# Two-layer transformer step for one prompt and eight sample tokens

A Trainium2 kernel in Tile, and a series of changes to it. Each change is traced through the code, then its result is given.

The kernel keeps the activations feature-major in eight `xT` tiles of 512 prompt and 8 sample columns and runs feed-forward, mixer and cross-attention blocks over them. Most of the large fp32 matrix products are each made of three float32r products of high and low parts, and most feed-forward units use a seven-product scheme (`Seven`) in place of eight block products. Weights stream by DMA into `wraw` tiles and are split or combined on VectorE and ScalarE ahead of the TensorE work. Matmul results go to paired-bank PSUM tiles of tag `ps`, are scaled by the norm's `_rstd` on VectorE and split again for the next product. Tile orders the work through data dependencies, through the slots of each tag and through the code's `tc.issue_after` edges.

## The inputs

The reference program's inputs, by name, type and shape:

~~~text
x_prompt: float32 [1, 512, 1024]
x_sample: float32 [8, 1, 1024]
state_conv_a: float32 [1, 8, 30, 512]
state_conv_b: float32 [1, 8, 3, 512]
state_lru: float32 [1, 8, 512]
cache_k: float32 [1, 80, 128, 8, 128]
cache_v: float32 [1, 80, 128, 8, 128]
cache_mem_k: float32 [2, 8, 256, 4, 256]
cache_mem_v: float32 [2, 8, 256, 4, 256]
page_table: int32 [8, 8]
mem_prompt: float32 [1, 256, 1024]
ffn1_g: float32 [2, 1024]
ffn1_w_in: float32 [2, 1024, 5632]
ffn1_w_out: float32 [2, 2816, 1024]
mix_g: float32 [2, 1024]
even_w_in: float32 [1, 1024, 2048]
conv_a_w: float32 [1, 31, 512]
conv_a_b: float32 [1, 512]
conv_a_ln_g: float32 [1, 512]
conv_a_ln_b: float32 [1, 512]
conv_b_w: float32 [1, 4, 512]
conv_b_b: float32 [1, 512]
lru_w_a: float32 [1, 8, 64, 64]
lru_b_a: float32 [1, 512]
lru_w_x: float32 [1, 8, 64, 64]
lru_b_x: float32 [1, 512]
lru_lambda: float32 [1, 512]
even_w_out: float32 [1, 1024, 1024]
attn_w_in: float32 [1, 1024, 3072]
lam_q1: float32 [1, 64]
lam_k1: float32 [1, 64]
lam_q2: float32 [1, 64]
lam_k2: float32 [1, 64]
attn_subln_g: float32 [1, 128]
attn_w_out: float32 [1, 1024, 1024]
xattn_g: float32 [2, 1024]
xattn_w_q: float32 [2, 1024, 1024]
xattn_w_kv: float32 [2, 1024, 2048]
xattn_w_out: float32 [2, 1024, 1024]
ffn2_g: float32 [2, 1024]
ffn2_w_in: float32 [2, 1024, 5632]
ffn2_w_out: float32 [2, 2816, 1024]
final_g: float32 [1024]
~~~

## The kernel

This version passes the check below. Parts that the changes do not touch are left out, as marked.

~~~python
import math
from contextlib import ExitStack
import concourse.bass as bass
import concourse.tile as tile
from concourse import mybir
from concourse.masks import make_identity
F32 = mybir.dt.float32
R32 = mybir.dt.float32r
BF16 = mybir.dt.bfloat16
I32 = mybir.dt.int32
AF = mybir.ActivationFunctionType
OP = mybir.AluOpType
AX = mybir.AxisListType
P = 128
D = 1024
KT = 8
T = 512
NS = 8
TT = T + NS
FF = 2816
FT = FF // P
EPS = 1e-6
NEG = -1e30
W_A = 31
WB = 2
TB = 4
AB = 16
PGB0, PGB, PRB = 6, 2, 1
PGX, PGL = 2, 7
# ... lines 30 to 32 left out
C_V = 0.8
C_K, C_L, C_T = 1.15, 0.9, 1.0
C_XK0, C_XK1, C_XV0, C_XV1 = 0.4, 0.4, 0.8, 0.6
R_M = 1.0
KV1_EARLY = 2
MIX = 0.6
X1, X2 = (5.3, 4.0), (2.0, 2.0)
F1, F2 = 2.0, 0.7
LAM_INIT = 0.8 - 0.6 * math.exp(-0.3 * 1)
def f32(ap):
    return ap.bitcast(F32)
def halves(ap, n):
    return ap.rearrange("p (s n) -> p s n", s=2, n=n)
class Weights:
    def __init__(self, nc, raw_pool, split_pool, plan, ahead_raw=4, ahead_split=2):
        self.nc, self.raw_pool, self.split_pool, self.plan = nc, raw_pool, split_pool, plan
        self.ahead_raw, self.ahead_split = ahead_raw, ahead_split
        self.raw, self.parts = {}, {}
        self.n_raw = self.n_split = self.at = 0
    def _load(self, i):
        src, nk = self.plan[i][1:3]
        t = self.raw_pool.tile([P, KT, P], F32, name="wraw", tag="wraw")
        self.nc.sync.dma_start(t[:, :nk, :], src)
        self.raw[i] = t
    def _split(self, i):
# ... lines 58 to 62 left out
        hi = self.split_pool.tile([P, KT, P], R32, name="whi", tag="whi")
        lo = self.split_pool.tile([P, KT, P], R32, name="wlo", tag="wlo")
# ... lines 65 to 67 left out
    def load(self):
        while self.n_raw < min(len(self.plan), self.at + 1 + self.ahead_raw):
            self._load(self.n_raw)
            self.n_raw += 1
    def prime(self, ahead=None):
        self.load()
        while self.n_split < min(len(self.plan), self.at + 1 + (self.ahead_split if ahead is None else ahead)):
            self._split(self.n_split)
            self.n_split += 1
    def next(self, key, ahead=None):
        assert self.plan[self.at][0] == key, (self.plan[self.at][0], key)
        self.prime(ahead)
        hl = self.parts.pop(self.at)
        self.at += 1
        return hl
class Background:
    def __init__(self):
        self.gens, self.rate, self.budget, self.busy = [], 0.0, 0.0, False
    def add(self, gen):
        self.gens.append(gen)
    def step(self):
        self.busy = True
        c = None
        while self.gens and c is None:
            try:
                c = next(self.gens[0])
            except StopIteration:
                self.gens.pop(0)
        self.busy = False
        return c
# ... lines 98 to 110 left out
    def drain(self):
        while self.step() is not None:
            pass
class Filler:
    def __init__(self):
        self.gens, self.credit = [], 0.0
    def add(self, gen):
        self.gens.append(gen)
    def one(self):
        while self.gens:
            try:
# ... lines 122 to 125 left out
    def fill(self, us):
        self.credit += us
        while self.credit > 0:
            c = self.one()
            if c is None:
                self.credit = 0.0
                return
            self.credit -= c
    def until(self, cond):
        while not cond():
            assert self.one() is not None
    def all(self):
        while self.one() is not None:
            pass
def build(tc, a, outs):
    nc = tc.nc
    (o_yp, o_ys, o_pca, o_pcb, o_plru, o_pk, o_pv, o_pmk, o_pmv,
     o_sca, o_scb, o_slru, o_sk, o_sv) = outs
    ctx = ExitStack()
    V, S, G, PE = nc.vector, nc.scalar, nc.gpsimd, nc.tensor
    bg = Background()
    cst = ctx.enter_context(tc.tile_pool(name="cst", bufs=1))
    res = ctx.enter_context(tc.tile_pool(name="res", bufs=1))
    acts = ctx.enter_context(tc.tile_pool(name="acts", bufs=AB))
    wrawp = ctx.enter_context(tc.tile_pool(name="wrawp", bufs=4))
    wspl = ctx.enter_context(tc.tile_pool(name="wspl", bufs=WB))
    psp = ctx.enter_context(tc.tile_pool(name="psp", bufs=4, space=bass.MemoryType.PSUM))
    drp = ctx.enter_context(tc.tile_pool(name="drp", bufs=1, space=bass.MemoryType.DRAM))
    tmp = ctx.enter_context(tc.tile_pool(name="tmp", bufs=TB))
    def ps():
        return psp.tile([P, 2, 512], F32, name="ps", tag="ps")
    def t2(name="t2"):
        return tmp.tile([P, TT], F32, name=name, tag="t2")
    plan = []
    def wsrc(w, r0, nk, c0):
        return w[r0:r0 + nk * P, c0:c0 + P].rearrange("(k p) c -> p k c", p=P)
    def unit(key, w, r0, nk, c0, whole=False):
        plan.append((key, wsrc(w, r0, nk, c0), nk, whole))
    CHUNKS = [(0, 8), (8, 8), (16, 6)]
    CHUNKS_LAST = [(16, 6), (0, 8), (8, 8)]
    PLAIN = {"f1_0": (0, 1, 2, 8, 16), "f2_0": (0, 1, 2, 8, 16), "f1_1": (0, 8, 16)}
    LAG = 2
    def plan_ffn(tag, win, wout, chunks=CHUNKS, plain=None):
        for f0, nf in chunks:
            for f in range(f0, f0 + nf):
                whole = plain is not None and f not in plain
                unit((tag, "g", f), win, 0, KT, f * P, whole)
                unit((tag, "u", f), win, 0, KT, FF + f * P, whole)
            for o in range(KT):
                unit((tag, "o", f0, o), wout, f0 * P, nf, o * P)
    def plan_sq(tag, w, n=KT, o0=0, whole=False):
        for o in range(o0, n):
            unit((tag, o), w, 0, KT, o * P, whole)
# ... lines 179 to 205 left out
    ident = cst.tile([P, P], F32, name="ident")
    make_identity(nc, ident)
    ones = cst.tile([P, P], F32, name="ones")
    V.memset(ones, 1.0)
    eps_t = cst.tile([P, 1], F32, name="eps_t")
    V.memset(eps_t, EPS)
    xT = [res.tile([P, TT], F32, name=f"x{k}") for k in range(KT)]
    gains = cst.tile([P, 72], F32, name="gains")
    prmB = cst.tile([P, 45], F32, name="prmB")
    cw = cst.tile([P, W_A, 4], F32, name="cw")
    h0T = cst.tile([P, NS, 4], F32, name="h0T")
    def gcol(which, l, k):
        base = {"ffn1": 0, "mix": 16, "xattn": 32, "ffn2": 48, "final": 64}[which]
        c = base + l * 8 + k
        return gains[:, c:c + 1]
# ... lines 221 to 229 left out
    class Norm:
        def __init__(self, which, l, hilo=True, seven=None):
            self.which, self.l, self.hilo, self.seven = which, l, hilo, seven
            self.act, self.done = [], set()
            self.ss = res.tile([P, TT], F32, name="ssum", tag="ssum", bufs=1)
            self._rstd = res.tile([P, TT], F32, name="rstd", tag="rstd", bufs=1)
        def tile_(self, k, c0=0, c1=TT):
            self.parts(k, c0, c1)
            self.square(k, c0, c1)
            if self.seven and k % 2:
                for _ in self.seven.operands(self, k // 2):
                    pass
        def parts(self, k, c0=0, c1=TT):
            x = xT[k][:, c0:c1]
            if self.hilo:
                if len(self.act) == k:
                    self.act.append((acts.tile([P, TT], R32, name="ah", tag="ah"),
                                     acts.tile([P, TT], R32, name="al", tag="al")))
                ah, al = self.act[k]
                g = gcol(self.which, self.l, k)
                S.activation(ah[:, c0:c1], x, AF.Copy, scale=g)
                V.scalar_tensor_tensor(al[:, c0:c1], x, g, f32(ah[:, c0:c1]), op0=OP.mult, op1=OP.subtract)
        def square(self, k, c0=0, c1=TT):
            x = xT[k][:, c0:c1]
            if k == 0:
                S.activation(self.ss[:, c0:c1], x, AF.Square)
            else:
                sq = t2("sq")
                S.activation(sq[:, c0:c1], x, AF.Square)
                V.tensor_add(self.ss[:, c0:c1], self.ss[:, c0:c1], sq[:, c0:c1])
        def rstd(self, c0=0, c1=TT):
            if (c0, c1) not in self.done and (0, TT) not in self.done:
                todo = [r for r in ((0, T), (T, TT)) if r not in self.done and c0 <= r[0] and r[1] <= c1]
                if len(todo) == 2:
                    todo = [(0, TT)]
                for r in todo:
                    self._finish(*r)
                    self.done.add(r)
                self.done.add((c0, c1))
            return self._rstd[:, c0:c1]
        def _finish(self, c0, c1):
            n = (c1 - c0) // 2
            p = ps()
            for s in range(2):
                PE.matmul(p[:, s, :n], ones, self.ss[:, c0 + s * n:c0 + (s + 1) * n], start=True, stop=True)
            sd = t2("sd")
            S.activation(halves(sd[:, c0:c1], n), p[:, :, :n], AF.Ln, bias=eps_t, scale=1.0 / D)
            S.activation(self._rstd[:, c0:c1], sd[:, c0:c1], AF.Exp, scale=-0.5)
    H2 = TT // 2
    def mmq(p, hl, act, j, n, first, last):
        hi, lo = hl
        ah, al = act
        for m, (w, x) in enumerate(((hi, ah), (hi, al), (lo, ah))):
            for s in range(2):
                PE.matmul(p[:, s, :n], w[:, j, :], x[:, s * n:(s + 1) * n],
                          start=first and m == 0, stop=last and m == 2)
        us = 6 * n / 2340.0
        bg.tick(us)
        return us
    def mm3(p, hl, act, n, ks=None):
        ks = list(range(len(act)) if ks is None else ks)
        for j, k in enumerate(ks):
            mmq(p, hl, act[k], k, n, j == 0, j == len(ks) - 1)
    def mm3_gen(p, hl, act, n):
        for k in range(len(act)):
            yield mmq(p, hl, act[k], k, n, k == 0, k == len(act) - 1)
    def new_pair():
        return (acts.tile([P, TT], R32, name="ah", tag="ah"), acts.tile([P, TT], R32, name="al", tag="al"))
    def split(src, c0=0, c1=TT):
        hi, lo = new_pair()
        S.copy(hi[:, c0:c1], src[:, c0:c1])
        V.tensor_sub(lo[:, c0:c1], src[:, c0:c1], f32(hi[:, c0:c1]))
        return hi, lo
    split_act = []
    def split_psum(p, n):
        hi, lo = new_pair()
        split_act.append(S.copy(halves(hi[:, :2 * n], n), p[:, :, :n]))
        V.tensor_sub(halves(lo[:, :2 * n], n), p[:, :, :n], halves(f32(hi[:, :2 * n]), n))
        return hi, lo
    def scaled(p, rstd, name, out=None):
        n = rstd.shape[-1] // 2
        t = t2(name) if out is None else out
        V.tensor_mul(halves(t[:, :2 * n], n), p[:, :, :n], halves(rstd, n))
        return t
    class Seven:
        def __init__(self, pool):
            self.pool = pool
            self.T, self.last = {}, None
        def operands(self, nrm, j):
            e, o = xT[2 * j], xT[2 * j + 1]
            ge, go = (gcol(nrm.which, nrm.l, k) for k in (2 * j, 2 * j + 1))
            sc = self.pool.tile([P, 5, H2], F32, name="tsc", tag="tsc")
            xo = t2("xo")
            S.activation(sc[:, 0::4, :], e.rearrange("p (s n) -> p s n", s=2), AF.Copy, scale=ge)
            S.activation(xo, o, AF.Copy, scale=go)
            yield
            b22 = xo[:, H2:]
            V.tensor_sub(sc[:, 0, :], sc[:, 4, :], sc[:, 0, :])
            V.tensor_sub(sc[:, 1:3, :], sc[:, 0::4, :], b22[:, None, :].to_broadcast([P, 2, H2]))
            V.tensor_add(sc[:, 3, :], xo[:, :H2], sc[:, 1, :])
            yield
            hi = self.pool.tile([P, 4, H2], R32, name="th", tag=f"th{j}")
            lo = self.pool.tile([P, 4, H2], R32, name="tl", tag=f"tl{j}")
            S.copy(hi, sc[:, :4])
            V.tensor_sub(lo, sc[:, :4], f32(hi))
            self.T[j] = (hi, lo)
        def prep(self, tag, f, out):
            g = ws.next((tag, "g", f), 0)
            u = ws.next((tag, "u", f), 0)
            a11, a12 = g[:, 0::2, :], g[:, 1::2, :]
            a21, a22 = u[:, 0::2, :], u[:, 1::2, :]
            def pair(tag, pool, shape, bufs=None):
                kw = {} if bufs is None else {"bufs": bufs}
                return tuple(pool.tile(shape, R32, name=tag[0] + x, tag=tag[1] + x, **kw) for x in ("hi", "lo"))
            s12 = self.pool.tile([P, 2, 4, P], F32, name="sums", tag="sums", bufs=2)
            gh, gl = (wspl.tile([P, KT, P], R32, name=x, tag=x) for x in ("whi", "wlo"))
            V.tensor_add(s12[:, 0], a21, a22)
            S.copy(gh[:, :4], g[:, :4])
            yield
            V.tensor_sub(s12[:, 1], a11, s12[:, 0])
            S.copy(gh[:, 4:], g[:, 4:])
            yield
            V.tensor_sub(gl, g, f32(gh))
            h12, l12 = pair("ss", self.pool, [P, 2, 4, P], 3)
            S.copy(h12[:, 0], s12[:, 0])
            yield
            s43 = self.pool.tile([P, 2, 4, P], F32, name="sums", tag="sums", bufs=2)
            V.tensor_add(s43[:, 0], a12, s12[:, 1])
            S.copy(h12[:, 1], s12[:, 1])
            yield
            V.tensor_sub(l12, s12, f32(h12))
            V.tensor_sub(s43[:, 1], a21, a11)
            h43, l43 = pair("ss", self.pool, [P, 2, 4, P], 3)
            S.copy(h43[:, 0], s43[:, 0])
            yield
            S.copy(h43[:, 1], s43[:, 1])
            yield
            V.tensor_sub(l43, s43, f32(h43))
            h22, l22 = pair("ww", self.pool, [P, 4, P], 2)
            S.copy(h22, a22)
            V.tensor_sub(l22, a22, f32(h22))
            out.update(a11=(gh[:, 0::2, :], gl[:, 0::2, :]), a12=(gh[:, 1::2, :], gl[:, 1::2, :]), a22=(h22, l22),
                       s1=(h12[:, 0], l12[:, 0]), s2=(h12[:, 1], l12[:, 1]),
                       s4=(h43[:, 0], l43[:, 0]), s3=(h43[:, 1], l43[:, 1]))
        def product(self, dst, w, ops, first):
            with (tc.issue_after(self.last) if self.last else ExitStack()):
                for j in range(4):
                    xh, xl = ops(j)
                    for m, (wt, x) in enumerate(((w[0], xh), (w[0], xl), (w[1], xh))):
                        e = PE.matmul(dst[:, :H2], wt[:, j, :], x, start=first and j == 0 and m == 0,
                                      stop=j == 3 and m == 2, skip_group_check=True)
            self.last = e.ins
            bg.tick(12 * H2 / 2340.0)
        def run(self, nrm, w, step, before):
            def b(k, s):
                return lambda j: tuple(x[:, s * H2:(s + 1) * H2] for x in nrm.act[2 * j + k])
            def t(i):
                return lambda j: tuple(x[:, i, :] for x in self.T[j])
            pa, pc = ps(), ps()
            A, B, C, E = (p[:, s, :H2] for p in (pa, pc) for s in range(2))
            g, u = t2("g"), t2("u")
            lower, upper = slice(0, H2), slice(H2, TT)
            r = nrm.rstd()
            self.product(A, w["a11"], b(0, 0), True)
            S.copy(g[:, lower], A)
            before()
            step()
            self.product(B, w["s1"], t(0), True)
            S.copy(u[:, upper], B)
            step()
            self.product(C, w["a12"], b(1, 0), True)
            V.tensor_add(g[:, lower], g[:, lower], C)
            step()
            self.product(A, w["s2"], t(1), False)
            S.copy(g[:, upper], A)
            step()
            self.product(B, w["s4"], b(1, 1), False)
            V.tensor_add(g[:, upper], g[:, upper], B)
            V.tensor_mul(g, g, r)
            step()
            self.product(E, w["a22"], t(3), True)
            S.activation(g, g, AF.Silu)
            step()
            self.product(A, w["s3"], t(2), False)
            S.copy(u[:, lower], A)
            V.tensor_add(u[:, upper], u[:, upper], A)
            V.tensor_add(u[:, lower], u[:, lower], E)
            step()
            def rest():
                V.tensor_mul(u, g, u)
                return split(u)
            return rest
    def ffn7(tag, nrm, post, seven, chunks=CHUNKS, first=iter(())):
        plain = PLAIN[tag]
        for ci, (f0, nf) in enumerate(chunks):
            hs, after = [], []
            def rest():
                while after:
                    hs.append(after.pop(0)())
            def outs():
                ws.prime(0)
                for _ in range(6):
                    yield
                ws.prime(1)
            w = None
            for f in range(f0, f0 + nf):
                nxt, todo = {}, first
                def step():
                    next(todo, None)
                if f in plain:
                    pg = ps()
                    for _ in mm3_gen(pg, ws.next((tag, "g", f)), nrm.act, H2):
                        step()
                    g = scaled(pg, nrm.rstd(), "g")
                    S.activation(g, g, AF.Silu)
                    wu = ws.next((tag, "u", f))
                    if f + 1 < f0 + nf and f + 1 not in plain:
                        for _ in first:
                            pass
                        todo = seven.prep(tag, f + 1, nxt)
                    pu = ps()
                    for _ in mm3_gen(pu, wu, nrm.act, H2):
                        step()
                    rest()
                    def last(g=g, pu=pu):
                        u = t2("u")
                        V.tensor_mul(halves(u, H2), halves(g, H2), pu[:, :, :H2])
                        return split(u)
                    after.append(last)
                else:
                    todo = seven.prep(tag, f + 1, nxt) if f + 1 < f0 + nf else outs()
                    after.append(seven.run(nrm, w, step, rest))
                if todo is not first:
                    for _ in todo:
                        pass
                w = nxt
            rest()
            r = nrm.rstd()
            for o in range(KT):
                p = ps()
                mm3(p, ws.next((tag, "o", f0, o)), hs, H2)
                t = scaled(p, r, "t")
                V.scalar_tensor_tensor(xT[o], t, 0.5, xT[o], op0=OP.mult, op1=OP.add)
                if ci == len(chunks) - 1:
                    post(o)
    def ffn(tag, nrm, post, chunks=CHUNKS, lag=None):
        act = nrm.act
        for ci, (f0, nf) in enumerate(chunks):
            cols = T if lag and ci < LAG else TT
            n = cols // 2
            if lag and ci == LAG:
                lag()
            hs = []
            for f in range(f0, f0 + nf):
                pg = ps()
                mm3(pg, ws.next((tag, "g", f)), act, n)
                pu = ps()
                mm3(pu, ws.next((tag, "u", f)), act, n)
                g = scaled(pg, nrm.rstd(0, cols), "g")
                S.activation(g[:, :cols], g[:, :cols], AF.Silu)
                u = scaled(pu, nrm.rstd(0, cols), "u")
# ... lines 491 to 500 left out
    def to_rows(srcs, dst):
        for c, s in enumerate(srcs):
            n = s.shape[-1]
            PE.transpose(dst[:n, c // 4, (c % 4) * P:(c % 4 + 1) * P], s, ident)
    def row_scale(nrm, out, mult):
        r = nrm.rstd(0, TT) if (0, TT) in nrm.done else nrm.rstd(0, T)
        p = ps()
        for tb in range(4):
            PE.transpose(p[:, 0, tb * P:(tb + 1) * P], r[:, tb * P:(tb + 1) * P], ident)
        V.tensor_scalar(out, p[:, 0, :].rearrange("p (t c) -> p t c", t=4)[:, :, 0], mult, None, op0=OP.mult)
    scrK = [drp.tile([D, 256], F32, name=f"scrK{l}") for l in range(2)]
    scrV = [drp.tile([256, D], F32, name=f"scrV{l}") for l in range(2)]
    scrM = drp.tile([D, 256], F32, name="scrM")
    def mem_kv(l, memT, pool, units):
        pend = None
        def finish(o, kv, p):
            for tb in range(2):
                PE.transpose(p[:, 1, tb * P:(tb + 1) * P], kv[:, tb * P:(tb + 1) * P], ident)
            kvt = pool.tile([P, 2, P], F32, name="kvt", tag="kvt", bufs=1)
# ... lines 520 to 528 left out
        for o in units:
# ... lines 530 to 538 left out
            kv = pool.tile([P, 256], F32, name="kv", tag="kv", bufs=1)
# ... lines 540 to 543 left out
    with ExitStack() as ctx1:
        sp = ctx1.enter_context(tc.tile_pool(name="start", bufs=1))
        rb = sp.tile([45, P], F32, name="rb")
        rc = sp.tile([124, P], F32, name="rc")
        rh = sp.tile([32, P], F32, name="rh")
        ctx2 = ExitStack()
        sp = ctx2.enter_context(tc.tile_pool(name="xin", bufs=1))
        rg = sp.tile([72, P], F32, name="rg")
# ... lines 552 to 555 left out
        for tb in range(4):
            xi = sp.tile([P, D], F32, name=f"xin{tb}")
            nc.sync.dma_start(xi, a["x_prompt"][0, tb * P:(tb + 1) * P, :])
            xin.append(xi)
        xis = sp.tile([NS, D], F32, name="xis")
# ... lines 561 to 575 left out
        for k in range(KT):
            e = (V.tensor_copy if k // 2 % 2 == 0 else S.copy)(xT[k][:, :T], px[k // 2][:, k % 2, :])
            n0.parts(k)
        with tc.issue_after(e.ins):
            ws.prime(1)
        for k in range(KT):
            n0.square(k)
        ctx2.close()
        r = 0
        for nm in ("conv_a_b", "conv_a_ln_g", "conv_a_ln_b", "conv_b_b", "lru_b_a", "lru_b_x", "lru_lambda"):
# ... lines 586 to 591 left out
        def start_params():
            yield 10.0
            pg = ps()
            PE.transpose(pg[:, 0, :45], rb, ident[:45, :45])
            PE.transpose(pg[:, 0, 64:188], rc, ident[:124, :124])
            PE.transpose(pg[:, 0, 192:224], rh, ident[:32, :32])
            V.tensor_copy(prmB, pg[:, 0, :45])
            V.tensor_copy(cw.rearrange("p t i -> p (t i)"), pg[:, 0, 64:188])
            V.tensor_copy(h0T.rearrange("p b i -> p (b i)"), pg[:, 0, 192:224])
            yield 0.1
        bg.rate = 0.3
        bg.add(start_params())
        nmix = Norm("mix", 0)
        seven = Seven(ctx1.enter_context(tc.tile_pool(name="seven", bufs=1)))
        ffn7("f1_0", n0, nmix.tile_, seven, first=(x for j in range(KT // 2) for x in seven.operands(n0, j)))
        bg.drain()
    def even_mixer(nrm, post):
        act = nrm.act
        def big(tag):
            return acts.tile([P, TT], F32, name="big" + tag, tag=tag)
        with tc.tile_pool(name="mix0", bufs=1) as mp:
            us = mp.tile([P, 4, NS, W_A], F32, name="us")
            rs = mp.tile([P, 4, NS, 4], F32, name="rs")
            ue = mp.tile([P, 4, 30 + T], F32, name="ue")
            re = mp.tile([P, 4, 3 + T], F32, name="re")
            mem = mp.tile([P, 2, D], F32, name="mem")
            S.dma_start(mem, a["mem_prompt"][0].rearrange("(t p) d -> p t d", p=P))
            hist = mp.tile([120, 2, 512], F32, name="hist", tag="stg")
            G.dma_start(hist, a["state_conv_a"][0].rearrange("(q b) t c -> (b t) q c", q=2))
            histb = mp.tile([24, 512], F32, name="histb", tag="stgb")
            G.dma_start(histb, a["state_conv_b"][0].rearrange("b t c -> (b t) c"))
            gws = []
            for nm in ("lru_w_a", "lru_w_x"):
                gw = mp.tile([P, 4, P], F32, name=nm, tag="gw")
# ... lines 626 to 629 left out
                gh = mp.tile([P, 4, P], R32, name=nm + "h")
                gl = mp.tile([P, 4, P], R32, name=nm + "l")
# ... lines 632 to 638 left out
            def prep():
                for i in range(4):
                    p = ps()
                    for q in range(2):
                        PE.transpose(p[:, 0, q * 120:(q + 1) * 120], hist[:, q, i * P:(i + 1) * P], ident[:120, :120])
                    V.tensor_copy(us[:, i, :, 0:30], p[:, 0, :240].rearrange("p (b t) -> p b t", t=30))
                    yield 0.4
                p = ps()
                for i in range(4):
                    PE.transpose(p[:, 0, i * 24:(i + 1) * 24], histb[:, i * P:(i + 1) * P], ident[:24, :24])
                V.tensor_copy(rs[:, :, :, 0:3], p[:, 0, :96].rearrange("p (i b t) -> p i b t", i=4, t=3))
                yield 0.4
                for kk in range(0, KT, 2):
                    p = ps()
                    for j in range(2):
                        for tb in range(2):
                            PE.transpose(p[:, j, tb * P:(tb + 1) * P], mem[:, tb, (kk + j) * P:(kk + j + 1) * P], ident)
                    S.copy(memT[:, kk:kk + 2, :], p[:, :, :256])
                    yield 0.7
            memT = mp.tile([P, KT, 256], F32, name="memT")
            acc, mix = [big("ah") for _ in range(4)], [None] * 8
            prod = mp.tile([P, NS, W_A], F32, name="prod")
# ... lines 661 to 695 left out
            ch = mp.tile([P, 4], F32, name="ch")
            cc = mp.tile([P, 4], F32, name="cc")
            def decay():
                sm = mp.tile([P, 5, 4], F32, name="sm")
# ... lines 700 to 718 left out
            hl = mp.tile([P, 4, 1 + NS], F32, name="hl")
# ... lines 720 to 771 left out
            def norm_a():
# ... lines 773 to 791 left out
                for i in range(4):
# ... lines 793 to 795 left out
                    yield 1.0
            def both(x, y):
                gens, owed = [x, y], [0.0, 0.0]
                while gens:
# ... lines 800 to 827 left out
            for o in range(KT):
# ... lines 829 to 837 left out
                if o == 3:
# ... lines 839 to 842 left out
                    st = mp.tile([32, 2, 512], F32, name="st", tag="stg")
# ... lines 844 to 847 left out
                if o == 4:
# ... lines 849 to 852 left out
                    st = mp.tile([32, 2, 512], F32, name="st2", tag="stg")
# ... lines 854 to 857 left out
                if o == 5:
# ... lines 859 to 861 left out
                    st = mp.tile([1 + NS, 512], F32, name="st3", tag="stgb")
# ... lines 863 to 867 left out
    class Pages:
        def __init__(self, pool, bufs):
            self.slots, self.k, self.loads, self.t = [(pool, bufs)] * bufs, 0, [], {}
            self.n = self.at = 0
        def more(self, pool, bufs):
            self.slots, self.k = [(pool, bufs)] * bufs + self.slots[self.k:] + self.slots[:self.k], 0
        def less(self, pool):
            self.slots, self.k = [x for x in self.slots[self.k:] + self.slots[:self.k] if x[0] is not pool], 0
        def add(self, loads):
            self.loads += loads
        def group(self):
            return 1 if len(self.slots) < 4 else 2 if len(self.slots) < 6 else 3
        def next(self):
            while self.n < min(len(self.loads), self.at + len(self.slots)):
                pool, bufs = self.slots[self.k]
                self.k = (self.k + 1) % len(self.slots)
                t = pool.tile([P, D], F32, name="page", tag="pg", bufs=bufs)
                self.loads[self.n](t)
                self.t[self.n] = t
                self.n += 1
            t = self.t.pop(self.at)
            self.at += 1
            return t
    def wload(src, nk):
        def f(t):
            G.dma_start(t.rearrange("p (k c) -> p k c", c=P)[:, :nk], src)
        return f
    def unit_loads(units):
        return [wload(s, nk) for s, nk in units]
    def small_linear(inp, units, pool, pages):
# ... lines 898 to 911 left out
        rows = pool.tile([P, D], F32, name="rows", tag="pr", bufs=PRB)
# ... lines 913 to 922 left out
        out = pool.tile([P, KT, NS], F32, name="sl", tag="sl", bufs=2)
# ... lines 924 to 926 left out
    def sq_units(w, nk=KT):
        return [(wsrc(w, 0, nk, o * P), nk) for o in range(KT)]
    def pad32(pool, name):
        t = pool.tile([P, KT, 32], F32, name=name, tag=name, bufs=1)
        G.memset(t, 0.0)
        return t
    def rows_to_dram(qs, pool, name):
        p = ps()
        to_rows([qs[:, f, :] for f in range(KT)], p)
        r = pool.tile([NS, D], F32, name="qrow", tag="pr", bufs=PRB)
        S.copy(r.rearrange("p (s n) -> p s n", s=2), p[:NS])
        d = drp.tile([NS, D], F32, name=name)
        G.dma_start(d, r)
        return d
    def av_rows_to_features(p, dst, g, pool, by_head):
        rows = pool.tile([P, D], F32, name="rows", tag="pr", bufs=PRB)
# ... lines 943 to 958 left out
    MEM_BT = [(b, t) for b in range(NS) for t in range(2)]
    def mem_loads(l):
        def mload(src, b, t):
            def f(tl):
                G.dma_start(tl, a[src][l, b, t * P:(t + 1) * P].rearrange("p h d -> p (h d)"))
            return f
        return [mload(src, b, t) for src in ("cache_mem_k", "cache_mem_v") for b, t in MEM_BT]
    def xattn_sample(l, qs, pool, dst, pages):
        qd = rows_to_dram(qs, pool, f"qxd{l}")
        yield 1.0
        sc = pool.tile([P, 2, 32], F32, name="xsc", tag="xsc", bufs=1)
        for b, t in MEM_BT:
            if t == 0:
                bq = pool.tile([P, D], F32, name="bq", tag="bq")
                G.dma_start(bq, qd[b:b + 1, :].to_broadcast([P, D]))
            kt = pages.next()
            for h in range(4):
                c = slice(h * 256, (h + 1) * 256)
                pr = pool.tile([P, 256 if l == 0 else D], F32, name="prx", tag="prx" if l == 0 else "pr",
# ... lines 978 to 985 left out
        st = pool.tile([32, 4], F32, name="xst", tag="xst", bufs=1)
        pr = pool.tile([32, D], F32, name="xpr", tag="pr", bufs=PRB)[:, :256]
# ... lines 988 to 998 left out
        pT = pool.tile([P, 2, 32], F32, name="xpT", tag="xpT", bufs=1)
# ... lines 1000 to 1020 left out
    class XHead:
        def __init__(self, l, pool, h, q, rs16):
            self.l, self.pool, self.h, self.q, self.rs16 = l, pool, h, q, rs16
            kr = pool.tile([P, 2, 256], F32, name="kvr", tag="kvr", bufs=2)
            nc.sync.dma_start(kr, scrK[l].rearrange("(f p) t -> p f t", p=P)[:, 2 * h:2 * h + 2, :])
            self.kp = pool.tile([P, 2, 2, 256], R32, name="kvs", tag="kvs", bufs=4)
            S.copy(self.kp[:, 0], kr)
            V.tensor_sub(self.kp[:, 1], kr, f32(self.kp[:, 0]))
            vr = pool.tile([P, 2, 256], F32, name="kvr", tag="kvr", bufs=2)
            nc.sync.dma_start(vr, scrV[l].rearrange("(t p) d -> p t d", p=P)[:, :, h * 256:(h + 1) * 256])
            self.vp = pool.tile([P, 2, 2, 256], R32, name="kvs", tag="kvs", bufs=4)
            S.copy(self.vp[:, 0], vr)
            V.tensor_sub(self.vp[:, 1], vr, f32(self.vp[:, 0]))
        def scores(self):
# ... lines 1035 to 1043 left out
            st = self.pool.tile([P, 4, 4], F32, name="st", tag="st", bufs=2)
            pr = self.pr = self.pool.tile([P, 4, 256], F32, name="pr4", tag="pr4", bufs=2)
# ... lines 1046 to 1055 left out
        def weights(self):
# ... lines 1057 to 1060 left out
            self.wh = self.pool.tile([P, 2, T], R32, name="wTh", tag="wTh", bufs=1)
            self.wl = self.pool.tile([P, 2, T], R32, name="wTl", tag="wTl", bufs=1)
# ... lines 1063 to 1083 left out
        def __init__(self, tag, O, post):
            self.tag, self.O, self.post, self.early = tag, O, post, []
# ... lines 1086 to 1103 left out
    def xattn(l, nrm, nnext, pool, cols, on_q, extra, first):
        act, n = nrm.act, cols // 2
        rs16 = pool.tile([P, 4], F32, name="rs16", tag="rs16", bufs=1)
# ... lines 1107 to 1124 left out
        O = []
# ... lines 1126 to 1144 left out
    def xattn0(nrm, nnext):
        with tc.tile_pool(name="xa0", bufs=2) as pool:
            qs = pool.tile([P, KT, NS], F32, name="qs", tag="qs", bufs=1)
            os_ = pad32(pool, "pad")
            def on_q(f, p):
                V.tensor_mul(qs[:, f, :], p[:, 1, H2 - NS:H2], nrm.rstd()[:, T:])
# ... lines 1151 to 1160 left out
            def extra(fl):
                def g():
                    bg.add(chain())
                    yield 0.0
                fl.add(g())
# ... lines 1166 to 1171 left out
    idb = cst.tile([P, P], BF16, name="idb")
    V.tensor_copy(idb, ident)
    maskb = cst.tile([P, P], BF16, name="maskb")
    comb = cst.tile([64, 32], F32, name="comb")
    V.tensor_add(comb, ident[:64, 0:32], ident[:64, 32:64])
    ind = cst.tile([P, 2], F32, name="ind")
# ... lines 1178 to 1180 left out
    idx = cst.tile([P, 64], I32, name="idx")
    lamc = cst.tile([P, 4], F32, name="lamc")
    gsub = cst.tile([P, 1], F32, name="gsub")
    V.tensor_scalar(gsub, sublnG, 1.0 - LAM_INIT, None, op0=OP.mult)
    with tc.tile_pool(name="l1c", bufs=1) as lp:
        jp = lp.tile([P, P], F32, name="jp")
        G.iota(jp, pattern=[[1, P]], base=0, channel_multiplier=-1, allow_small_or_imprecise_dtypes=True)
        V.tensor_scalar(maskb, jp, 0.0, NEG, op0=OP.is_gt, op1=OP.mult)
        pr_ = lp.tile([P, 1], F32, name="pr_")
        G.iota(pr_, pattern=[[0, 1]], base=0, channel_multiplier=1, allow_small_or_imprecise_dtypes=True)
        pti = lp.tile([P, 64], I32, name="pti")
        G.dma_start(pti, a["page_table"].rearrange("b j -> (b j)")[None, :].to_broadcast([P, 64]))
        ptf = lp.tile([P, 64], F32, name="ptf")
        V.tensor_copy(ptf, pti)
        V.tensor_scalar(idx, ptf, 128.0, pr_, op0=OP.mult, op1=OP.add)
        lq = lp.tile([P, 4, 64], F32, name="lq")
        for j, nm in enumerate(("lam_q1", "lam_k1", "lam_q2", "lam_k2")):
            G.dma_start(lq[:, j, :], a[nm].to_broadcast([P, 64]))
        for j in range(2):
# ... lines 1200 to 1207 left out
    rowco = lamc[:64, 3:4]
    with tc.tile_pool(name="seven", bufs=1) as pool:
        seven = Seven(pool)
        n1 = Norm("ffn1", 1, seven=seven)
        ffn7("f2_0", nf, n1.tile_, seven, first=(x for j in range(KT // 2) for x in seven.operands(nf, j)))
        nmix = Norm("mix", 1)
        ffn7("f1_1", n1, nmix.tile_, seven)
    def self_attn_sample(qs, ks, vs, pool, dst, ready, pages, page_order):
        qd = rows_to_dram(qs, pool, "qad")
        yield 1.0
        kc = a["cache_k"][0].rearrange("n p h d -> (n p) (h d)")
        vc = a["cache_v"][0].rearrange("n p h d -> (n p) (h d)")
        def pload(src, b, j):
            def f(t):
                G.indirect_dma_start(out=t, out_offset=None, in_=src,
                                     in_offset=bass.IndirectOffsetOnAxis(ap=idx[:, b * 8 + j:b * 8 + j + 1], axis=0))
            return f
        att = pool.tile([P, KT, NS], F32, name="atts", tag="atts", bufs=1)
        pn = pool.tile([P, KT, NS], F32, name="pn", tag="pn", bufs=1)
# ... lines 1227 to 1241 left out
        its = {(c, g): iter(order[g]) for c in "kv" for g in range(2)}
        pages.add([pload(kc if x[0] == "k" else vc, *next(its[x])) for x in seq])
        page_order()
        w_all = [None, None]
        def k_steps(g):
            sc = pool.tile([P, 8, 64], F32, name="sc", tag="sc", bufs=2)
            def reduce(b, j, pr):
                V.reduce_sum(sc[:, j, :].rearrange("p (m h b) -> p h m b", m=2, h=8)[:, :, :, b % 4],
                             pr.rearrange("p (h m d) -> p h m d", h=8, m=2), axis=AX.X)
            for b, j in order[g]:
                if j == 0:
                    bq = pool.tile([P, D], F32, name="bq", tag="bq")
                    G.dma_start(bq, qd[b:b + 1, :].to_broadcast([P, D]))
                kt = pages.next()
                pr = pool.tile([P, D], F32, name="pr", tag="pr", bufs=PRB)
# ... lines 1257 to 1261 left out
        def softmax(g):
# ... lines 1263 to 1266 left out
            pg_ = pool.tile([P, KT, 4], F32, name="pg_", tag="pg_", bufs=1)
# ... lines 1268 to 1273 left out
            st = pool.tile([64, 8], F32, name="sst", tag="sst", bufs=1)
# ... lines 1275 to 1280 left out
            pm = pool.tile([64, 2, 512], F32, name="pm", tag="pr", bufs=PRB)
# ... lines 1282 to 1295 left out
            w = pool.tile([P, 9, 32], F32, name="w", tag="sw", bufs=2)
# ... lines 1297 to 1355 left out
    def layer1(nrm, nx, nf, sp):
        act = nrm.act
        qs = sp.tile([P, KT, NS], F32, name="qs", tag="qs", bufs=1)
        ks = sp.tile([P, KT, NS], F32, name="ks", tag="ks", bufs=1)
        vs = sp.tile([P, KT, NS], F32, name="vs", tag="vs", bufs=1)
        xs = sp.tile([P, KT, NS], F32, name="xs", tag="xs", bufs=1)
        pad = pad32(sp, "pad")
        def sample_norm(which, xs):
            sq = sp.tile([P, KT, NS], F32, name="sqs", tag="sqs", bufs=1)
            s8 = sp.tile([P, 2, NS], F32, name="s8", tag="s8", bufs=1)
# ... lines 1366 to 1386 left out
        def page_order():
            pages.add(unit_loads(wsq["mo"]) + unit_loads(wsq["xq"]) + mem_loads(1) + unit_loads(wsq["xo"]))
            for x in late:
                pages.add(unit_loads(x))
# ... lines 1391 to 1402 left out
        with tc.tile_pool(name="at1", bufs=2) as pool:
            rs8 = pool.tile([P, 4], F32, name="rs8", tag="rs8", bufs=1)
# ... lines 1405 to 1417 left out
            def due():
                for x in later:
                    x[0] -= 1
                while later and later[0][0] <= 0:
                    later.pop(0)[1]()
            memT = pool.tile([P, KT, 256], F32, name="memT", tag="memT", bufs=1)
            nc.sync.dma_start(memT, scrM.rearrange("(k p) t -> p k t", p=P))
            def kv_gen():
                for h in range(KT):
# ... lines 1427 to 1432 left out
                    kp = pool.tile([P, 2, T], R32, name="kp", tag="kp")
                    S.copy(kp[:, 0], k_[:, :T])
                    V.tensor_sub(kp[:, 1], k_[:, :T], f32(kp[:, 0]))
                    def k_rows(h=h, t=k_):
# ... lines 1437 to 1439 left out
                        kr = pool.tile([P, 4, P], F32, name="kr", tag="kr")
# ... lines 1441 to 1449 left out
                    vp = pool.tile([P, 2, 4, P], R32, name="vp", tag="vp")
                    def v_rows(h=h, t=v_, vp=vp):
# ... lines 1452 to 1454 left out
                        vr = pool.tile([P, 4, P], F32, name="kr", tag="kr")
# ... lines 1456 to 1467 left out
            O = []
# ... lines 1469 to 1473 left out
            def blks(t, qb):
                return t[:, qb:3 * min(qb, 2) + qb + 1:3, :]
            def A(h, qb):
# ... lines 1477 to 1487 left out
                st = pool.tile([P, 5, 2], F32, name="ast", tag="ast", bufs=3)
# ... lines 1489 to 1491 left out
                pr = pool.tile([P, 2, T], F32, name="apr", tag="apr")
# ... lines 1493 to 1501 left out
            def B(h, qb):
                if qb == 0:
                    for part in "hl":
                        wt[part] = pool.tile([P, 10, P], R32, name="wt" + part, tag="wt" + part, bufs=1)
# ... lines 1506 to 1541 left out
            N = 4 * KT
# ... lines 1543 to 1563 left out
        with tc.tile_pool(name="xa1", bufs=2) as pool, tc.tile_pool(name="pgx", bufs=2) as px:
# ... lines 1565 to 1568 left out
        def lag():
            bg.drain()
            for src, dst in ((ks, o_sk), (vs, o_sv)):
                p = ps()
                to_rows([src[:, f, :] for f in range(KT)], p)
                r = sp.tile([NS, D], F32, name="qrow", tag="pr", bufs=PRB)
# ... lines 1575 to 1598 left out
    with ExitStack() as ctx2:
        sp = ctx2.enter_context(tc.tile_pool(name="smp", bufs=2))
        lag, pages = layer1(nmix, nx, nf, sp)
        pages.more(ctx2.enter_context(tc.tile_pool(name="late", bufs=2)), PGL)
# ... lines 1603 to 1605 left out
        def post(o):
# ... lines 1607 to 1609 left out
            xg.append(acts.tile([P, TT], F32, name="xg", tag="ah"))
# ... lines 1611 to 1619 left out
    with tc.tile_pool(name="fin", bufs=2) as pool:
        sq7 = t2("sq7")
        S.activation(sq7, xT[KT - 1], AF.Square)
        r5 = pool.tile([P, 5], F32, name="r5", bufs=1)
# ... lines 1624 to 1626 left out
        def sums(src, first):
            for tb in range(5):
                n = P if tb < 4 else NS
                PE.matmul(pss[:n, tb // 4, tb % 4:tb % 4 + 1], src[:, toks[tb]], ones[:, 0:1],
                          start=first and tb % 4 == 0, stop=not first, skip_group_check=True)
        def rows(tb):
            p = ps()
            to_rows([xg[k][:, toks[tb]] for k in range(KT)], p)
            return p
        sums(nl.ss, True)
        p = rows(4)
        ys = pool.tile([NS, 2, 512], F32, name="ys", bufs=1)
        V.tensor_copy(ys, p[:NS])
        sums(sq7, False)
        S.activation(r5[:, 0:4], pss[:, 0, 0:4], AF.Sqrt, bias=eps_t, scale=1.0 / D)
        S.activation(r5[:NS, 4:5], pss[:NS, 1, 0:1], AF.Sqrt, bias=eps_t[:NS], scale=1.0 / D)
        V.reciprocal(r5, r5)
        for tb in range(4):
            p = rows(tb)
            for s in range(2):
                y = pool.tile([P, 512], F32, name="y", tag="y", bufs=8)
                if tb % 2 == 0:
                    V.tensor_scalar(y, p[:, s], r5[:, tb:tb + 1], None, op0=OP.mult)
                else:
                    S.activation(y, p[:, s], AF.Copy, scale=r5[:, tb:tb + 1])
                nc.sync.dma_start(o_yp[0, toks[tb], s * 512:(s + 1) * 512], y)
        V.tensor_scalar(ys, ys, r5[:NS, 4:5], None, op0=OP.mult)
        S.dma_start(o_ys[:, 0, :], ys.rearrange("p s n -> p (s n)"))
    ctx.close()
_INS = ['x_prompt', 'x_sample', 'state_conv_a', 'state_conv_b', 'state_lru', 'cache_k', 'cache_v', 'cache_mem_k',
        'cache_mem_v', 'page_table', 'mem_prompt', 'ffn1_g', 'ffn1_w_in', 'ffn1_w_out', 'mix_g', 'even_w_in',
        'conv_a_w', 'conv_a_b', 'conv_a_ln_g', 'conv_a_ln_b', 'conv_b_w', 'conv_b_b', 'lru_w_a', 'lru_b_a',
# ... lines 1659 to 1661 left out
_OUTS = [((1, 512, 1024), 'float32'), ((8, 1, 1024), 'float32'), ((1, 1, 30, 512), 'float32'),
# ... lines 1663 to 1666 left out
def kernel(**inputs):
    import numpy as _np
    import concourse.bacc as _bacc
    from concourse.bass_utils import run_bass_kernel_spmd as _run
    nc = _bacc.Bacc("TRN2", target_bir_lowering=False, num_devices=1)
    arrays, args = {}, {}
    for name in _INS:
        a = _np.asarray(inputs[name])
        arrays[f"in_{name}_dram"] = _np.ascontiguousarray(a)
        args[name] = nc.dram_tensor(f"in_{name}_dram", a.shape, mybir.dt.from_np(a.dtype), kind="ExternalInput").ap()
    outs = [nc.dram_tensor(f"out_{i}_dram", shape, mybir.dt.from_np(_np.dtype(dtype)), kind="ExternalOutput").ap()
            for i, (shape, dtype) in enumerate(_OUTS)]
    with tile.TileContext(nc) as tc:
        build(tc, args, outs)
    r = _run(nc, [arrays], core_ids=[0])
# ... lines 1682 to 1684 left out
~~~

## The check

Each version is built for the chip and then run in the instruction-level simulator with its race detector on. The run must end, and the outputs must be finite and agree with the reference within bounds. A version can fail by a data race (a PSUM bank conflict among them), a semaphore race, a deadlock, NaN or inf, wrong values, a read of memory that it has not written, or a refusal by the build. The simulator fills memory that was never written with NaN and refuses most reads of bytes that still belong to an earlier tile. Tile gives a tile its slot at its first write; tiles of one tag take their slots in the order in which the code first writes them, while other ready work may be reordered; a deadlock over slots is found when the kernel is built.

## Change 1, to the kernel above

~~~diff
--- before.py
+++ after.py
@@ -149,11 +149,21 @@
     acts = ctx.enter_context(tc.tile_pool(name="acts", bufs=AB))
     wrawp = ctx.enter_context(tc.tile_pool(name="wrawp", bufs=4))
     wspl = ctx.enter_context(tc.tile_pool(name="wspl", bufs=WB))
-    psp = ctx.enter_context(tc.tile_pool(name="psp", bufs=4, space=bass.MemoryType.PSUM))
+    psum = {"ctx": ExitStack()}
+    def banks(single):
+        psum["ctx"].close()
+        psum["ctx"] = ExitStack()
+        psum["two"] = psum["ctx"].enter_context(
+            tc.tile_pool(name="psp", bufs=2 if single else 4, space=bass.MemoryType.PSUM))
+        if single:
+            psum["one"] = psum["ctx"].enter_context(tc.tile_pool(name="ps1", bufs=4, space=bass.MemoryType.PSUM))
+    banks(False)
     drp = ctx.enter_context(tc.tile_pool(name="drp", bufs=1, space=bass.MemoryType.DRAM))
     tmp = ctx.enter_context(tc.tile_pool(name="tmp", bufs=TB))
     def ps():
-        return psp.tile([P, 2, 512], F32, name="ps", tag="ps")
+        return psum["two"].tile([P, 2, 512], F32, name="ps", tag="ps")
+    def ps1():
+        return psum["one"].tile([P, 512], F32, name="p1", tag="p1")
     def t2(name="t2"):
         return tmp.tile([P, TT], F32, name=name, tag="t2")
     plan = []
@@ -255,7 +265,10 @@
                 S.activation(self.ss[:, c0:c1], x, AF.Square)
             else:
                 sq = t2("sq")
-                S.activation(sq[:, c0:c1], x, AF.Square)
+                e = S.activation(sq[:, c0:c1], x, AF.Square)
+                if k == KT - 1 and self.hilo and c1 > T - 1 and c0 == 0:
+                    with tc.issue_after(e.ins):
+                        S.preload_act_table_set("natural_log_exp_and_others")
                 V.tensor_add(self.ss[:, c0:c1], self.ss[:, c0:c1], sq[:, c0:c1])
         def rstd(self, c0=0, c1=TT):
             if (c0, c1) not in self.done and (0, TT) not in self.done:
@@ -385,8 +398,9 @@
                 return lambda j: tuple(x[:, s * H2:(s + 1) * H2] for x in nrm.act[2 * j + k])
             def t(i):
                 return lambda j: tuple(x[:, i, :] for x in self.T[j])
-            pa, pc = ps(), ps()
-            A, B, C, E = (p[:, s, :H2] for p in (pa, pc) for s in range(2))
+            A, B = ps1()[:, :H2], ps1()[:, :H2]
+            pc = ps()
+            C, E = (pc[:, s, :H2] for s in range(2))
             g, u = t2("g"), t2("u")
             lower, upper = slice(0, H2), slice(H2, TT)
             r = nrm.rstd()
@@ -440,15 +454,16 @@
                     pg = ps()
                     for _ in mm3_gen(pg, ws.next((tag, "g", f)), nrm.act, H2):
                         step()
-                    g = scaled(pg, nrm.rstd(), "g")
-                    S.activation(g, g, AF.Silu)
                     wu = ws.next((tag, "u", f))
                     if f + 1 < f0 + nf and f + 1 not in plain:
                         for _ in first:
                             pass
                         todo = seven.prep(tag, f + 1, nxt)
                     pu = ps()
-                    for _ in mm3_gen(pu, wu, nrm.act, H2):
+                    for j, _ in enumerate(mm3_gen(pu, wu, nrm.act, H2)):
+                        if j == (4 if f == f0 else 0):
+                            g = scaled(pg, nrm.rstd(), "g")
+                            S.activation(g, g, AF.Silu)
                         step()
                     rest()
                     def last(g=g, pu=pu):
@@ -603,8 +618,10 @@
         bg.add(start_params())
         nmix = Norm("mix", 0)
         seven = Seven(ctx1.enter_context(tc.tile_pool(name="seven", bufs=1)))
+        banks(True)
         ffn7("f1_0", n0, nmix.tile_, seven, first=(x for j in range(KT // 2) for x in seven.operands(n0, j)))
         bg.drain()
+        banks(False)
     def even_mixer(nrm, post):
         act = nrm.act
         def big(tag):
@@ -1208,10 +1225,12 @@
     rowco = lamc[:64, 3:4]
     with tc.tile_pool(name="seven", bufs=1) as pool:
         seven = Seven(pool)
+        banks(True)
         n1 = Norm("ffn1", 1, seven=seven)
         ffn7("f2_0", nf, n1.tile_, seven, first=(x for j in range(KT // 2) for x in seven.operands(nf, j)))
         nmix = Norm("mix", 1)
         ffn7("f1_1", n1, nmix.tile_, seven)
+        banks(False)
     def self_attn_sample(qs, ks, vs, pool, dst, ready, pages, page_order):
         qd = rows_to_dram(qs, pool, "qad")
         yield 1.0
@@ -1652,6 +1671,7 @@
                 nc.sync.dma_start(o_yp[0, toks[tb], s * 512:(s + 1) * 512], y)
         V.tensor_scalar(ys, ys, r5[:NS, 4:5], None, op0=OP.mult)
         S.dma_start(o_ys[:, 0, :], ys.rearrange("p s n -> p (s n)"))
+    psum["ctx"].close()
     ctx.close()
 _INS = ['x_prompt', 'x_sample', 'state_conv_a', 'state_conv_b', 'state_lru', 'cache_k', 'cache_v', 'cache_mem_k',
         'cache_mem_v', 'page_table', 'mem_prompt', 'ffn1_g', 'ffn1_w_in', 'ffn1_w_out', 'mix_g', 'even_w_in',
~~~

This change makes the PSUM pool switchable between pairs only and pairs plus single banks, gives `seven.run` single banks for `A` and `B`, preloads an activation table and delays the gate's scaling in plain units. Two things are to be checked: whether `_finish` can get a `ps` slot while `pg` and `pu` hold theirs, and whether every tile of a pool is finished with when `banks` closes it.

Under `banks(True)` the pool `psp` has `bufs=2`. In unit 0 of `f1_0`, the gate's matmuls first write `pg` and the up projection's first write `pu`: 2 of 2 slots. `g = scaled(pg, nrm.rstd(), "g")` now stands inside the second loop at `j == 4`, after five `mmq` calls on `pu`. `n0.done` starts empty, so `rstd()` calls `_finish`, whose `p = ps()` is a third tile of tag `ps`.

`p` needs the slot of `pg` or `pu`. `pg` is read by the `V.tensor_mul` in `scaled`, which also reads `_rstd`; `_rstd` comes by `AF.Exp` from `sd`, and `sd` by `AF.Ln` from `p`. `pu` is read in `last`, which multiplies by that same `g`. Both holders wait for `p`, and `p` waits for a holder: three tiles, two slots, a closed circle.

The pool closings are in order: `start_params` takes and reads its `ps` tile between two yields, and `rest()` empties `after` at each chunk's end before `banks(False)`. The build still cannot place `p`.

Verdict: it deadlocks.

Result: the version deadlocked.

~~~text
DeadlockException: Deadlock detected!
Tile ps_425 (needed by I-426, InstMatmult from kernel.py::287) is waiting for a slot of tag 'ps' (without tag= or offset=, a tile's tag is its name) of pool 'psp' (bufs=2); all of that tag's slots are held by ps_291, ps_390.
Tile whi_455 (needed by I-457, InstTensorCopy from kernel.py::65) is waiting for a slot of tag 'whi' (without tag= or offset=, a tile's tag is its name) of pool 'wspl' (bufs=2); all of that tag's slots are held by whi_292, whi_386.
Tile wraw_622 (needed by I-623, InstDMACopy from kernel.py::55) is waiting for a slot of tag 'wraw' (without tag= or offset=, a tile's tag is its name) of pool 'wrawp' (bufs=4); all of that tag's slots are held by wraw_137, wraw_384, wraw_453, wraw_572.
[cut]
~~~

## Change 2, to the kernel above

~~~diff
--- before.py
+++ after.py
@@ -149,11 +149,22 @@
     acts = ctx.enter_context(tc.tile_pool(name="acts", bufs=AB))
     wrawp = ctx.enter_context(tc.tile_pool(name="wrawp", bufs=4))
     wspl = ctx.enter_context(tc.tile_pool(name="wspl", bufs=WB))
-    psp = ctx.enter_context(tc.tile_pool(name="psp", bufs=4, space=bass.MemoryType.PSUM))
+    psum = {"ctx": ExitStack()}
+    def banks(single):
+        psum["ctx"].close()
+        psum["ctx"] = ExitStack()
+        psum["two"] = psum["ctx"].enter_context(
+            tc.tile_pool(name="psp", bufs=2 if single else 4, space=bass.MemoryType.PSUM))
+        psum["one"] = None
+        if single:
+            psum["one"] = psum["ctx"].enter_context(tc.tile_pool(name="ps1", bufs=4, space=bass.MemoryType.PSUM))
+    banks(False)
     drp = ctx.enter_context(tc.tile_pool(name="drp", bufs=1, space=bass.MemoryType.DRAM))
     tmp = ctx.enter_context(tc.tile_pool(name="tmp", bufs=TB))
     def ps():
-        return psp.tile([P, 2, 512], F32, name="ps", tag="ps")
+        return psum["two"].tile([P, 2, 512], F32, name="ps", tag="ps")
+    def ps1():
+        return psum["one"].tile([P, 512], F32, name="p1", tag="p1")
     def t2(name="t2"):
         return tmp.tile([P, TT], F32, name=name, tag="t2")
     plan = []
@@ -255,7 +266,10 @@
                 S.activation(self.ss[:, c0:c1], x, AF.Square)
             else:
                 sq = t2("sq")
-                S.activation(sq[:, c0:c1], x, AF.Square)
+                e = S.activation(sq[:, c0:c1], x, AF.Square)
+                if k == KT - 1 and self.hilo and c1 > T - 1 and c0 == 0:
+                    with tc.issue_after(e.ins):
+                        S.preload_act_table_set("natural_log_exp_and_others")
                 V.tensor_add(self.ss[:, c0:c1], self.ss[:, c0:c1], sq[:, c0:c1])
         def rstd(self, c0=0, c1=TT):
             if (c0, c1) not in self.done and (0, TT) not in self.done:
@@ -269,11 +283,16 @@
             return self._rstd[:, c0:c1]
         def _finish(self, c0, c1):
             n = (c1 - c0) // 2
-            p = ps()
+            sd = t2("sd")
+            both = None if psum["one"] else ps()
             for s in range(2):
-                PE.matmul(p[:, s, :n], ones, self.ss[:, c0 + s * n:c0 + (s + 1) * n], start=True, stop=True)
-            sd = t2("sd")
-            S.activation(halves(sd[:, c0:c1], n), p[:, :, :n], AF.Ln, bias=eps_t, scale=1.0 / D)
+                c = slice(c0 + s * n, c0 + (s + 1) * n)
+                p = ps1() if both is None else both[:, s]
+                PE.matmul(p[:, :n], ones, self.ss[:, c], start=True, stop=True)
+                if both is None:
+                    S.activation(sd[:, c], p[:, :n], AF.Ln, bias=eps_t, scale=1.0 / D)
+            if both is not None:
+                S.activation(halves(sd[:, c0:c1], n), both[:, :, :n], AF.Ln, bias=eps_t, scale=1.0 / D)
             S.activation(self._rstd[:, c0:c1], sd[:, c0:c1], AF.Exp, scale=-0.5)
     H2 = TT // 2
     def mmq(p, hl, act, j, n, first, last):
@@ -385,8 +404,9 @@
                 return lambda j: tuple(x[:, s * H2:(s + 1) * H2] for x in nrm.act[2 * j + k])
             def t(i):
                 return lambda j: tuple(x[:, i, :] for x in self.T[j])
-            pa, pc = ps(), ps()
-            A, B, C, E = (p[:, s, :H2] for p in (pa, pc) for s in range(2))
+            A, B = ps1()[:, :H2], ps1()[:, :H2]
+            pc = ps()
+            C, E = (pc[:, s, :H2] for s in range(2))
             g, u = t2("g"), t2("u")
             lower, upper = slice(0, H2), slice(H2, TT)
             r = nrm.rstd()
@@ -440,15 +460,16 @@
                     pg = ps()
                     for _ in mm3_gen(pg, ws.next((tag, "g", f)), nrm.act, H2):
                         step()
-                    g = scaled(pg, nrm.rstd(), "g")
-                    S.activation(g, g, AF.Silu)
                     wu = ws.next((tag, "u", f))
                     if f + 1 < f0 + nf and f + 1 not in plain:
                         for _ in first:
                             pass
                         todo = seven.prep(tag, f + 1, nxt)
                     pu = ps()
-                    for _ in mm3_gen(pu, wu, nrm.act, H2):
+                    for j, _ in enumerate(mm3_gen(pu, wu, nrm.act, H2)):
+                        if j == (4 if f == f0 else 0):
+                            g = scaled(pg, nrm.rstd(), "g")
+                            S.activation(g, g, AF.Silu)
                         step()
                     rest()
                     def last(g=g, pu=pu):
@@ -457,6 +478,9 @@
                         return split(u)
                     after.append(last)
                 else:
+                    if not psum["one"]:
+                        rest()
+                        banks(True)
                     todo = seven.prep(tag, f + 1, nxt) if f + 1 < f0 + nf else outs()
                     after.append(seven.run(nrm, w, step, rest))
                 if todo is not first:
@@ -605,6 +629,7 @@
         seven = Seven(ctx1.enter_context(tc.tile_pool(name="seven", bufs=1)))
         ffn7("f1_0", n0, nmix.tile_, seven, first=(x for j in range(KT // 2) for x in seven.operands(n0, j)))
         bg.drain()
+        banks(False)
     def even_mixer(nrm, post):
         act = nrm.act
         def big(tag):
@@ -1212,6 +1237,7 @@
         ffn7("f2_0", nf, n1.tile_, seven, first=(x for j in range(KT // 2) for x in seven.operands(nf, j)))
         nmix = Norm("mix", 1)
         ffn7("f1_1", n1, nmix.tile_, seven)
+        banks(False)
     def self_attn_sample(qs, ks, vs, pool, dst, ready, pages, page_order):
         qd = rows_to_dram(qs, pool, "qad")
         yield 1.0
@@ -1652,6 +1678,7 @@
                 nc.sync.dma_start(o_yp[0, toks[tb], s * 512:(s + 1) * 512], y)
         V.tensor_scalar(ys, ys, r5[:NS, 4:5], None, op0=OP.mult)
         S.dma_start(o_ys[:, 0, :], ys.rearrange("p s n -> p (s n)"))
+    psum["ctx"].close()
     ctx.close()
 _INS = ['x_prompt', 'x_sample', 'state_conv_a', 'state_conv_b', 'state_lru', 'cache_k', 'cache_v', 'cache_mem_k',
         'cache_mem_v', 'page_table', 'mem_prompt', 'ffn1_g', 'ffn1_w_in', 'ffn1_w_out', 'mix_g', 'even_w_in',
~~~

This change makes the PSUM pool switchable, moving to single banks at the first seven-product unit, lets `_finish` use either layout, preloads an activation table and delays the gate's scaling in plain units. Two things are to be checked: whether no `ps` tile is used after `banks(True)` closes its pool, and whether `_finish` always finds a slot that does not wait for its own `rstd`.

In `f1_0` and `f2_0` units 0, 1 and 2 are plain, so the switch comes at unit 3. Each `pg` has been read by its `scaled`. The `last` of units 0 and 1 ran in the `rest()` of units 1 and 2, and the `rest()` in front of `banks(True)` runs unit 2's, so every read of a `pu` is traced before the close and ahead of `run`'s first write. `start_params` takes, writes and reads its `ps` tile between two yields. The new pools take 2 × 2 + 4 × 1 = 8 banks, which is what the Trainium skill's page "PSUM — Partial Sum Buffer" gives each partition.

For `n0` and `nf`, `psum["one"]` is `None` in unit 0 and `psp` has four slots: `pg`, `pu` and `both` are three, and `after` is empty. For `n1`, in `f1_1`, the single banks are already open, so `_finish` takes two `p1` tiles. Their four slots served `A` and `B` of earlier runs, whose readers stand in `run` and need nothing from `n1`. The other norms that call `_finish` do so under `banks(False)`, with the four pairs of the kernel above. Every call finds a slot.

Verdict: it passes the check.

Result: the version passed the check.

## Change 3, on top of change 2

~~~diff
--- before.py
+++ after.py
@@ -283,16 +283,11 @@
             return self._rstd[:, c0:c1]
         def _finish(self, c0, c1):
             n = (c1 - c0) // 2
+            p = ps()
+            for s in range(2):
+                PE.matmul(p[:, s, :n], ones, self.ss[:, c0 + s * n:c0 + (s + 1) * n], start=True, stop=True)
             sd = t2("sd")
-            both = None if psum["one"] else ps()
-            for s in range(2):
-                c = slice(c0 + s * n, c0 + (s + 1) * n)
-                p = ps1() if both is None else both[:, s]
-                PE.matmul(p[:, :n], ones, self.ss[:, c], start=True, stop=True)
-                if both is None:
-                    S.activation(sd[:, c], p[:, :n], AF.Ln, bias=eps_t, scale=1.0 / D)
-            if both is not None:
-                S.activation(halves(sd[:, c0:c1], n), both[:, :, :n], AF.Ln, bias=eps_t, scale=1.0 / D)
+            S.activation(halves(sd[:, c0:c1], n), p[:, :, :n], AF.Ln, bias=eps_t, scale=1.0 / D)
             S.activation(self._rstd[:, c0:c1], sd[:, c0:c1], AF.Exp, scale=-0.5)
     H2 = TT // 2
     def mmq(p, hl, act, j, n, first, last):
@@ -404,9 +399,8 @@
                 return lambda j: tuple(x[:, s * H2:(s + 1) * H2] for x in nrm.act[2 * j + k])
             def t(i):
                 return lambda j: tuple(x[:, i, :] for x in self.T[j])
-            A, B = ps1()[:, :H2], ps1()[:, :H2]
-            pc = ps()
-            C, E = (pc[:, s, :H2] for s in range(2))
+            pa, pc = ps(), ps()
+            A, B, C, E = (p[:, s, :H2] for p in (pa, pc) for s in range(2))
             g, u = t2("g"), t2("u")
             lower, upper = slice(0, H2), slice(H2, TT)
             r = nrm.rstd()
@@ -478,9 +472,6 @@
                         return split(u)
                     after.append(last)
                 else:
-                    if not psum["one"]:
-                        rest()
-                        banks(True)
                     todo = seven.prep(tag, f + 1, nxt) if f + 1 < f0 + nf else outs()
                     after.append(seven.run(nrm, w, step, rest))
                 if todo is not first:
@@ -627,6 +618,7 @@
         bg.add(start_params())
         nmix = Norm("mix", 0)
         seven = Seven(ctx1.enter_context(tc.tile_pool(name="seven", bufs=1)))
+        banks(True)
         ffn7("f1_0", n0, nmix.tile_, seven, first=(x for j in range(KT // 2) for x in seven.operands(n0, j)))
         bg.drain()
         banks(False)
@@ -1233,6 +1225,7 @@
     rowco = lamc[:64, 3:4]
     with tc.tile_pool(name="seven", bufs=1) as pool:
         seven = Seven(pool)
+        banks(True)
         n1 = Norm("ffn1", 1, seven=seven)
         ffn7("f2_0", nf, n1.tile_, seven, first=(x for j in range(KT // 2) for x in seven.operands(nf, j)))
         nmix = Norm("mix", 1)
~~~

This change returns `_finish` and `seven.run` to paired `ps` tiles and calls `banks(True)` before each group of `ffn7` calls instead of at the first seven-product unit. Two things are to be checked: whether `pa` and `pc` in `seven.run` can get both `ps` slots from earlier tiles, and whether the `ps` tile in `_finish` gets a slot independently of the `scaled` call that needs its result.

`seven.run` first writes `pa` in the product into `A` and `pc` in the product into `C`; between them `before()` runs the pending `last`. After a plain unit, `pg` is read by `scaled`, which needs neither, so `pa` can take its slot. `pu` is read by that `last`, whose `u` of tag `t2` is first written after `run`'s `g`; it so needs `pa` but not `pc`. From one run to the next, every read of `A`, `B`, `C` and `E` stands in `run` itself. Both slots come free in turn.

`banks(True)` now precedes `ffn7("f1_0", ...)`, so unit 0 already has `psp` with `bufs=2`. There `pg` and `pu` are written first and hold both slots. At `j == 4` of the loop on `pu`, `scaled(pg, nrm.rstd(), "g")` calls `_finish`, and its `p = ps()` is the third tile.

`pg` goes free after `scaled`, which needs `_rstd`; `_rstd` needs `sd`, and `sd` needs `p`. `pu` goes free after `last`, which needs the `g` from that `scaled`. `p` needs one of those two slots. The circle closes in unit 0, before the first `seven.run`.

Verdict: it deadlocks.

Result: the version deadlocked.

~~~text
DeadlockException: Deadlock detected!
Tile ps_425 (needed by I-426, InstMatmult from kernel.py::288) is waiting for a slot of tag 'ps' (without tag= or offset=, a tile's tag is its name) of pool 'psp' (bufs=2); all of that tag's slots are held by ps_291, ps_390.
Tile whi_455 (needed by I-457, InstTensorCopy from kernel.py::65) is waiting for a slot of tag 'whi' (without tag= or offset=, a tile's tag is its name) of pool 'wspl' (bufs=2); all of that tag's slots are held by whi_292, whi_386.
Tile wraw_622 (needed by I-623, InstDMACopy from kernel.py::55) is waiting for a slot of tag 'wraw' (without tag= or offset=, a tile's tag is its name) of pool 'wrawp' (bufs=4); all of that tag's slots are held by wraw_137, wraw_384, wraw_453, wraw_572.
[cut]
~~~
